# Start-up constants and early TensorE work, the transpose-and-split helpers on VectorE, and the placement of the convolution taps

A Trainium2 kernel in raw Bass, reviewed for correctness before it was run.

## The reference

~~~python
import math
import jax, jax.numpy as jnp
from jax import lax
import numpy as np
D_MODEL = 2048
BATCH = 1
SEQ = 256
DEPTH = 1
CHUNK = 64
Q_BLOCK = 128
D_MIX = D_MODEL
M_HEADS = 4
M_DV = D_MIX // 2 // M_HEADS
M_DQK = M_DV // 2
M_QK = 2 * M_HEADS * M_DQK
CONV_W = 4
A_HEADS = 4
A_DV = D_MIX // 2 // A_HEADS
A_DQK = A_DV // 2
D_FF = -(-8 * D_MODEL // (3 * 256)) * 256
RMS_EPS = 1e-6
NEG = -1e30
IN_SIZES = (M_QK, M_HEADS * M_DV, M_HEADS * M_DV, M_HEADS, M_HEADS,
            A_HEADS * 2 * A_DQK, A_HEADS * 2 * A_DQK, A_HEADS * A_DV)
N_IN = sum(IN_SIZES)
kernel_name = 'hymba_mlstm_diffattn_block'
def rms_norm(x, g):
    xf = x.astype(jnp.float32)
    y = xf * lax.rsqrt(jnp.mean(xf * xf, axis=-1, keepdims=True) + RMS_EPS)
    return (y * g.astype(jnp.float32)).astype(x.dtype)
def causal_dwconv(x, w, b):
    c = x.shape[-1]
    y = lax.conv_general_dilated(x, w[:, None, :].astype(x.dtype), window_strides=(1,),
                                 padding=[(CONV_W - 1, 0)],
                                 dimension_numbers=('NWC', 'WIO', 'NWC'),
                                 feature_group_count=c)
    return y + b.astype(x.dtype)
def mlstm_chunkwise(q, k, v, i_pre, f_pre):
    B, H, S, dqk = q.shape
    dv = v.shape[-1]
    L = CHUNK
    NC = S // L
    f32 = jnp.float32
    qc = q.astype(f32).reshape(B, H, NC, L, dqk)
    kc = k.astype(f32).reshape(B, H, NC, L, dqk)
    vc = v.astype(f32).reshape(B, H, NC, L, dv)
    log_f = jax.nn.log_sigmoid(f_pre).reshape(B, H, NC, L)
    log_i = i_pre.reshape(B, H, NC, L)
    b = jnp.cumsum(log_f, axis=-1)
    g = b[..., -1]
    a = g[..., None] - b + log_i
    m_loc = jnp.max(a, axis=-1)
    w_loc = jnp.exp(a - m_loc[..., None])
    C_loc = jnp.einsum('bhcs,bhcsv,bhcsk->bhcvk', w_loc, vc, kc)
    n_loc = jnp.einsum('bhcs,bhcsk->bhck', w_loc, kc)
    def step(carry, inp):
        C, n, m = carry
        g_c, m_c, C_c, n_c = inp
        m_new = jnp.maximum(g_c + m, m_c)
        s_old = jnp.exp(g_c + m - m_new)
        s_loc = jnp.exp(m_c - m_new)
        C_new = s_old[..., None, None] * C + s_loc[..., None, None] * C_c
        n_new = s_old[..., None] * n + s_loc[..., None] * n_c
        return (C_new, n_new, m_new), (C, n, m)
    init = (jnp.zeros((B, H, dv, dqk), f32), jnp.zeros((B, H, dqk), f32),
            jnp.full((B, H), NEG, f32))
    xs = (jnp.moveaxis(g, 2, 0), jnp.moveaxis(m_loc, 2, 0),
          jnp.moveaxis(C_loc, 2, 0), jnp.moveaxis(n_loc, 2, 0))
    _, (C_prev, n_prev, m_prev) = lax.scan(step, init, xs)
    C_prev = jnp.moveaxis(C_prev, 0, 2)
    n_prev = jnp.moveaxis(n_prev, 0, 2)
    m_prev = jnp.moveaxis(m_prev, 0, 2)
    causal = jnp.tril(jnp.ones((L, L), dtype=bool))
    D = b[..., :, None] - b[..., None, :] + log_i[..., None, :]
    D = jnp.where(causal, D, NEG)
    inter_log = b + m_prev[..., None]
    m_t = jnp.maximum(inter_log, jnp.max(D, axis=-1))
    W = jnp.exp(D - m_t[..., None]) * jnp.einsum('bhctk,bhcsk->bhcts', qc, kc)
    s_inter = jnp.exp(inter_log - m_t)
    num = (jnp.einsum('bhcts,bhcsv->bhctv', W, vc)
           + s_inter[..., None] * jnp.einsum('bhcvk,bhctk->bhctv', C_prev, qc))
    den = W.sum(-1) + s_inter * jnp.einsum('bhck,bhctk->bhct', n_prev, qc)
    h = num / jnp.maximum(jnp.abs(den), jnp.exp(-m_t))[..., None]
    return h.reshape(B, H, S, dv).astype(v.dtype)
def diff_attention(q, k, v, lam):
    B, H, _, S, d = q.shape
    dv = v.shape[-1]
    nqb = S // Q_BLOCK
    scale = d ** -0.5
    k_chunk = jnp.arange(S) // CHUNK
    vf = v.astype(jnp.float32)
    qb = jnp.moveaxis(q.reshape(B, H, 2, nqb, Q_BLOCK, d), 3, 0)
    def block(args):
        q_blk, blk = args
        s = jnp.einsum('bhcqd,bhckd->bhcqk', q_blk, k).astype(jnp.float32) * scale
        q_chunk = (blk * Q_BLOCK + jnp.arange(Q_BLOCK)) // CHUNK
        mask = k_chunk[None, :] <= q_chunk[:, None]
        p = jax.nn.softmax(jnp.where(mask, s, NEG), axis=-1)
        attn = p[:, :, 0] - lam * p[:, :, 1]
        return jnp.einsum('bhqk,bhkv->bhqv', attn, vf)
    out = lax.map(block, (qb, jnp.arange(nqb)))
    return jnp.moveaxis(out, 0, 2).reshape(B, H, S, dv).astype(v.dtype)
def mixer(h, layer_idx, w_in, conv_w, conv_b, i_bias, f_bias, m_norm_w, q_norm_w, k_norm_w,
          lambda_q1, lambda_k1, lambda_q2, lambda_k2, a_norm_w, w_out):
    B, S, _ = h.shape
    f32 = jnp.float32
    split_idx = np.cumsum(IN_SIZES)[:-1].tolist()
    proj = h @ w_in
    m_qk, m_v, m_o, m_i, m_f, a_q, a_k, a_v = jnp.split(proj, split_idx, axis=-1)
    def heads(t, d):
        return t.reshape(B, S, -1, d).transpose(0, 2, 1, 3)
    m_qk = jax.nn.silu(causal_dwconv(m_qk, conv_w, conv_b))
    m_q, m_k = jnp.split(m_qk, 2, axis=-1)
    m_q = heads(m_q, M_DQK)
    m_k = heads(m_k, M_DQK) * (M_DQK ** -0.5)
    m_v = heads(m_v, M_DV)
    i_pre = (m_i.astype(f32) + i_bias.astype(f32)).transpose(0, 2, 1)
    f_pre = (m_f.astype(f32) + f_bias.astype(f32)).transpose(0, 2, 1)
    hm = mlstm_chunkwise(m_q, m_k, m_v, i_pre, f_pre)
    hm = rms_norm(hm.transpose(0, 2, 1, 3), m_norm_w).reshape(B, S, -1) * jax.nn.sigmoid(m_o)
    a_q = rms_norm(a_q.reshape(B, S, A_HEADS, 2, A_DQK), q_norm_w).transpose(0, 2, 3, 1, 4)
    a_k = rms_norm(a_k.reshape(B, S, A_HEADS, 2, A_DQK), k_norm_w).transpose(0, 2, 3, 1, 4)
    a_v = heads(a_v, A_DV)
    lam_init = 0.8 - 0.6 * math.exp(-0.3 * layer_idx)
    lam = (jnp.exp(jnp.sum(lambda_q1.astype(f32) * lambda_k1.astype(f32)))
           - jnp.exp(jnp.sum(lambda_q2.astype(f32) * lambda_k2.astype(f32))) + lam_init)
    ha = diff_attention(a_q, a_k, a_v, lam)
    ha = (rms_norm(ha.transpose(0, 2, 1, 3), a_norm_w) * (1.0 - lam_init)).reshape(B, S, -1)
    return jnp.concatenate([hm, ha.astype(hm.dtype)], axis=-1) @ w_out
def swiglu(h, w_gate, w_up, w_down):
    return (jax.nn.silu(h @ w_gate) * (h @ w_up)) @ w_down
def setup_inputs(seed: int = 0) -> dict:
    key = jax.random.key(seed)
    ks = jax.random.split(key, 20)
    f32 = jnp.float32
    def nrm(k, shape, scale):
        return jax.random.normal(k, shape, f32) * scale
    return {
        'x': nrm(ks[0], (BATCH, SEQ, D_MODEL), 1.0),
        'norm1_w': 1.0 + nrm(ks[1], (DEPTH, D_MODEL), 0.02),
        'w_in': nrm(ks[2], (DEPTH, D_MODEL, N_IN), D_MODEL ** -0.5),
        'conv_w': nrm(ks[3], (DEPTH, CONV_W, M_QK), CONV_W ** -0.5),
        'conv_b': nrm(ks[4], (DEPTH, M_QK), 0.02),
        'i_bias': nrm(ks[5], (DEPTH, M_HEADS), 0.1),
        'f_bias': jnp.linspace(3.0, 6.0, M_HEADS, dtype=f32)[None, :] + nrm(ks[6], (DEPTH, M_HEADS), 0.1),
        'm_norm_w': 1.0 + nrm(ks[7], (DEPTH, M_HEADS, M_DV), 0.02),
        'q_norm_w': 1.0 + nrm(ks[8], (DEPTH, A_DQK), 0.02),
        'k_norm_w': 1.0 + nrm(ks[9], (DEPTH, A_DQK), 0.02),
        'lambda_q1': nrm(ks[10], (DEPTH, A_DQK), 0.1),
        'lambda_k1': nrm(ks[11], (DEPTH, A_DQK), 0.1),
        'lambda_q2': nrm(ks[12], (DEPTH, A_DQK), 0.1),
        'lambda_k2': nrm(ks[13], (DEPTH, A_DQK), 0.1),
        'a_norm_w': 1.0 + nrm(ks[14], (DEPTH, A_HEADS, A_DV), 0.02),
        'w_out': nrm(ks[15], (DEPTH, D_MIX, D_MODEL), D_MIX ** -0.5),
        'norm2_w': 1.0 + nrm(ks[16], (DEPTH, D_MODEL), 0.02),
        'w_gate': nrm(ks[17], (DEPTH, D_MODEL, D_FF), D_MODEL ** -0.5),
        'w_up': nrm(ks[18], (DEPTH, D_MODEL, D_FF), D_MODEL ** -0.5),
        'w_down': nrm(ks[19], (DEPTH, D_FF, D_MODEL), D_FF ** -0.5),
    }
def reference(x, norm1_w, w_in, conv_w, conv_b, i_bias, f_bias, m_norm_w, q_norm_w, k_norm_w,
              lambda_q1, lambda_k1, lambda_q2, lambda_k2, a_norm_w, w_out, norm2_w,
              w_gate, w_up, w_down):
    for l in range(DEPTH):
        h = rms_norm(x, norm1_w[l])
        x = x + mixer(h, l, w_in[l], conv_w[l], conv_b[l], i_bias[l], f_bias[l], m_norm_w[l],
                      q_norm_w[l], k_norm_w[l], lambda_q1[l], lambda_k1[l], lambda_q2[l],
                      lambda_k2[l], a_norm_w[l], w_out[l])
        h = rms_norm(x, norm2_w[l])
        x = x + swiglu(h, w_gate[l], w_up[l], w_down[l])
    return x
_drawn_inputs = setup_inputs
def setup_inputs(seed=0):
    import zlib
    import numpy as np
    out = dict(_drawn_inputs(seed))
    spreads = {}
    factors = {'conv_b': 8.0,
     'i_bias': 8.0,
     'm_norm_w': 8.0,
     'q_norm_w': 4.743,
     'k_norm_w': 4.469,
     'a_norm_w': 5.546,
     'norm2_w': 4.558}
    for name, (base, spread) in spreads.items():
        noise = np.random.default_rng([zlib.crc32(name.encode()), seed]).standard_normal(out[name].shape)
        drawn = base * np.exp(spread * noise) if base else spread * noise
        out[name] = __import__('jax').numpy.asarray(drawn.astype(out[name].dtype))
    for name, factor in factors.items():
        out[name] = (out[name] * factor).astype(out[name].dtype)
    return out
~~~

## The kernel before

This version passed the check below.

Parts that the change does not touch are left out, as marked.

~~~python
import math
from contextlib import ExitStack
import numpy as np
import concourse.bass as bass
from concourse import mybir
F32 = mybir.dt.float32
F32R = mybir.dt.float32r
ALU = mybir.AluOpType
ACT = mybir.ActivationFunctionType
AX = mybir.AxisListType
P = 128
SEQ = 256
TT = SEQ // P
D = 2048
KT = D // P
D_FF = 5632
KF = D_FF // P
NG = 512
CH = 2 * NG
HEADS = 4
DQK = 128
DV = 256
CONV_W = 4
EPS = 1e-6
NEG = -1e30
LAM_INIT = 0.8 - 0.6 * math.exp(-0.3 * 0)
SCALE = DQK ** -0.5
RAW = 4
SPLIT = 4
C_MQK, C_MV, C_MO, C_IF = 0, 1024, 2048, 3072
C_AQ, C_AK, C_AV = 3080, 4104, 5128
G_AQ, G_AK, G_AV, G_MQ, G_MK, G_MV, G_MO = 0, 2, 4, 6, 7, 8, 10
IN_COLS = [C_AQ + NG * g for g in range(6)] + [NG * g for g in range(6)]
GC = KT // 2
IN_CHUNKS = len(IN_COLS) * GC
OUT0 = IN_CHUNKS
OUT_GROUPS = D // NG
FF0 = OUT0 + OUT_GROUPS * GC
FF_SLICES = D_FF // NG
FF_CHUNKS = 2 * GC
DOWN0 = FF0 + FF_SLICES * FF_CHUNKS
R_N1, R_N2, R_MN, R_AN, R_CW, R_CB, R_QN, R_KN, R_LAM = 0, 16, 32, 40, 48, 80, 88, 89, 90
N_PAR = 94
AT_PAR, AT_GATES, AT_ROWS, AT_COLS = 5, 14, 18, 28
AT_SCORE = [39 + 5 * h for h in range(HEADS)]
AT_PT = [p + 4 for p in AT_SCORE]
AT_PV = [p + 5 for p in AT_SCORE]
AT_Y = [p + 7 for p in AT_SCORE]
AT_CONV = [GC * (G_MQ + 1) + 7, GC * (G_MK + 1) + 7]
CONV_STEPS = (0, 2, 3)
AT_MS = [73 + 4 * h for h in range(HEADS)]
AT_MPV = [p + 4 for p in AT_MS]
AT_MY = [94, 99]
LAG = 3
def hybrid_block_kernel(nc, x, norm1_w, w_in, conv_w, conv_b, i_bias, f_bias, m_norm_w, q_norm_w,
                        k_norm_w, lambda_q1, lambda_k1, lambda_q2, lambda_k2, a_norm_w, w_out,
                        norm2_w, w_gate, w_up, w_down, out):
    ctx = ExitStack()
    with ctx:
        def sb(name, shape, dt=F32, stack=ctx, parts=P):
            return stack.enter_context(nc.sbuf_tensor(name, [parts] + shape, dt))
        def sem(name):
            return ctx.enter_context(nc.semaphore(name))
        res = sb("res", [TT, D])
        act_hi = sb("act_hi", [KT, SEQ], F32R)
        act_lo = sb("act_lo", [KT, SEQ], F32R)
        w_raw = sb("w_raw", [RAW, CH])
        w_hi = sb("w_hi", [SPLIT, CH], F32R)
        w_lo = sb("w_lo", [SPLIT, CH], F32R)
        stage = sb("stage", [TT, NG])
        scaled = sb("scaled", [TT, NG])
        gated = sb("gated", [TT, NG])
        ident = sb("ident", [P])
# ... lines 74 to 158 left out
        acc = [ctx.enter_context(nc.psum_tensor(f"acc{i}", [P, NG], F32)) for i in range(4)]
        aux = [ctx.enter_context(nc.psum_tensor(f"aux{i}", [P, NG], F32)) for i in range(4)]
# ... lines 161 to 164 left out
        acc_free = sem("acc_free")
        x_landed = [sem(f"x_landed{b}") for b in range(4)]
        par_landed = sem("par_landed")
        par2_landed = sem("par2_landed")
        wif_landed = sem("wif_landed")
        bias_landed = sem("bias_landed")
        zeroed = sem("zeroed")
        const_ready = sem("const_ready")
        ident_ready = sem("ident_ready")
        ones_ready = sem("ones_ready")
        par_turned = sem("par_turned")
        par_ready = sem("par_ready")
        turned = sem("turned")
        scaled_ready = sem("scaled_ready")
        turn_hi = sem("turn_hi")
        turn_lo = sem("turn_lo")
        x_squared = sem("x_squared")
        x_tot = sem("x_tot")
        x_root = sem("x_root")
# ... lines 184 to 254 left out
        def _(sp):
            def load(n, src, slot, wait=True):
                if wait:
                    sp.wait_ge(lo_done, n - (RAW - 1))
# ... lines 259 to 270 left out
            with sp.Fori(1, FF_SLICES + 1) as i:
                for c in range(FF_CHUNKS):
                    w = wgate_t if c < GC else wup_t
                    k = 2 * (c % GC)
                    load(i * FF_CHUNKS + (FF0 - FF_CHUNKS + c), w[:, k:k + 2, bass.ds(i * NG - NG, NG)], c % RAW)
# ... lines 276 to 278 left out
                        load(i * RAW + (DOWN0 + p * KF - RAW + k),
                             wdown_t[:, bass.ds(i * RAW + (k - RAW), 1), CH * p:CH * (p + 1)], k)
            for j in range(8):
                col, t = NG * (j // 2), j % 2
                sp.wait_ge(out_ready, j + 1)
                sp.dma_start(out_t[:, t, col:col + NG], res[:, t, col:col + NG]).then_inc(out_stored, 16)
            sp.wait_ge(out_stored, 16 * 8)
        @block.gpsimd
        def _(pool):
            pool.memset(ones[:], 1.0).then_inc(ones_ready, 1)
            pool.memset(ident[:], 0.0).then_inc(zeroed, 1)
            pool.wait_ge(zeroed, 1)
            pool.affine_select(out=ident[:], in_=ident[:], compare_op=ALU.not_equal, fill=1.0, base=0,
                               pattern=[[-1, P]], channel_multiplier=1).then_inc(ident_ready, 1)
            pool.memset(causal[:], 0.0).then_inc(zeroed, 1)
            pool.memset(chunk_mask[:], 0.0).then_inc(zeroed, 1)
            pool.memset(select[:], 0.0).then_inc(zeroed, 1)
            pool.memset(zero_row[:], 0.0).then_inc(const_ready, 1)
            pool.memset(mv[:, :, :, DV:DV + 1], 1.0).then_inc(const_ready, 1)
            pool.memset(eps, EPS).then_inc(const_ready, 1)
            pool.memset(one_col, 1.0).then_inc(const_ready, 1)
            pool.wait_ge(zeroed, 4)
            pool.affine_select(out=causal[:, 0:P], in_=causal[:, 0:P], compare_op=ALU.is_ge, fill=NEG,
                               base=0, pattern=[[1, P]], channel_multiplier=-1).then_inc(const_ready, 1)
            pool.affine_select(out=chunk_mask[:], in_=chunk_mask[:], compare_op=ALU.is_ge, fill=NEG,
                               base=-64, pattern=[[0, 2], [0, 64]], channel_multiplier=1).then_inc(const_ready, 1)
            pool.affine_select(out=select[:], in_=select[:], compare_op=ALU.not_equal, fill=1.0, base=0,
                               pattern=[[-1, HEADS], [0, P]], channel_multiplier=1).then_inc(const_ready, 1)
            rows = [(norm2_w[0], R_N2), (m_norm_w[0].rearrange("h d -> (h d)"), R_MN),
                    (a_norm_w[0].rearrange("h d -> (h d)"), R_AN),
                    (conv_w[0].rearrange("j c -> (j c)"), R_CW), (conv_b[0], R_CB),
                    (q_norm_w[0], R_QN), (k_norm_w[0], R_KN), (lambda_q1[0], R_LAM),
                    (lambda_q2[0], R_LAM + 1), (lambda_k1[0], R_LAM + 2), (lambda_k2[0], R_LAM + 3)]
            for src, r in rows:
                n = src.shape[0] // P
                pool.dma_start(par_rows2[r - R_N2:r - R_N2 + n, :],
                               src.rearrange("(r c) -> r c", c=P)).then_inc(par2_landed, 16)
            pool.dma_start(w_if[:], win_t[:, :, C_IF:C_IF + 8]).then_inc(wif_landed, 16)
            pool.dma_start(bias_if[:, 0:1], i_bias[0].rearrange("(h o) -> h o", o=1)).then_inc(bias_landed, 16)
            pool.dma_start(bias_if[:, 1:2], f_bias[0].rearrange("(h o) -> h o", o=1)).then_inc(bias_landed, 16)
        CONSTS = 7
        parts = (slice(0, P), slice(P, P + SEQ))
        @block.tensor
        def _(pe):
            def chunk(n, slot, banks, kts, width, hi, lo, first, last, by_bank=False):
                pe.wait_ge(lo_done, n + 1)
                for j in range(width):
                    for kk, k in enumerate(kts):
                        cols = slice(NG * (kk * width + j), NG * (kk * width + j + 1))
                        for t in range(TT):
                            tok = slice(P * t, P * (t + 1))
                            bank = banks[t][j]
                            pe.matmul(bank[:], hi[:, k, tok], w_lo[:, slot, cols],
                                      start=first and kk == 0, stop=False)
                            pe.matmul(bank[:], lo[:, k, tok], w_hi[:, slot, cols], start=False, stop=False)
                            mm = pe.matmul(bank[:], hi[:, k, tok], w_hi[:, slot, cols], start=False,
                                           stop=last and kk == len(kts) - 1)
                            if by_bank:
                                mm.then_inc(bank_done, 1)
                if not by_bank:
                    mm.then_inc(chunk_used, 1)
            def turn(src, banks, done):
                for t in range(TT):
                    for b in range(4):
                        mm = pe.transpose(banks[t][:, P * b:P * (b + 1)], src[:, t, P * b:P * (b + 1)], ident[:])
                    mm.then_inc(done, 1)
            def warm_up(times):
                for _ in range(times):
                    pe.matmul(acc[2][:, 0:P], ones[:], ones[:], start=True, stop=True)
            def turn_x(b):
                pe.wait_ge(x_landed[b], 16)
                if b >= 2:
                    pe.wait_ge(turn_lo, 2 * (b - 1))
                turn(res[:, :, NG * b:NG * (b + 1)], aux[2 * (b % 2):2 * (b % 2) + 2], turned)
            def gates():
                pe.wait_ge(wif_lo, 1)
                pe.wait_ge(const_ready, CONSTS)
                pe.wait_ge(turn_lo, 8)
                for t in range(TT):
                    o = aux[2][:, 16 * t:16 * t + 16]
                    for k in range(KT):
                        a, b = act_hi[:, k, P * t:P * (t + 1)], act_lo[:, k, P * t:P * (t + 1)]
                        pe.matmul(o, a, w_if_parts[:, k, :], start=(k == 0), stop=False)
                        pe.matmul(o[:, 0:8], b, w_if_parts[:, k, 0:8], start=False, stop=(k == KT - 1))
                pe.matmul(aux[2][:, 32:34], ones[:], lam_prod, start=True, stop=True).then_inc(gates_done, 1)
            def gate_rows():
                pe.wait_ge(gates_read, 1)
# ... lines 366 to 396 left out
            def attend(h):
# ... lines 398 to 404 left out
                pe.matmul(aux[3][:, DV:2 * DV], a_turn[:, 2 * P:3 * P], av[:, 1, v],
                          start=False, stop=True).then_inc(pv_done, 1)
            def turn_y(h):
                pe.wait_ge(y_scaled, h + 1)
# ... lines 409 to 413 left out
            def turn_mqk(j):
                pe.wait_ge(stage_ready, 10 + 2 * j)
                if j == 0:
                    pe.wait_ge(exped, HEADS)
                else:
                    pe.wait_ge(conv_done, j)
                for b in range(HEADS):
# ... lines 421 to 424 left out
            def lstm_scores(h):
                if h == 0:
                    pe.wait_ge(silu_done, 2)
                else:
                    pe.wait_ge(mw_ready, h)
                pe.matmul(aux[0][:, 0:SEQ], mk[:, h, 0:P], mq[:, h, :], start=True, stop=True)
                pe.matmul(aux[0][:, SEQ:SEQ + P], mk[:, h, P:SEQ], mq[:, h, P:SEQ], start=True, stop=True)
                pe.matmul(aux[1][:, 0:SEQ], select[:, h, :], neg_run[:], start=True,
                          stop=True).then_inc(m_scored, 1)
            def lstm_attend(h):
                pe.wait_ge(mw_ready, h + 1)
                pe.wait_ge(mv_ready, 2 * (h // 2 + 1))
                if h == 0:
                    pe.wait_ge(y_mul, HEADS)
                else:
                    pe.wait_ge(mnum_read, 2 * h)
                    pe.wait_ge(msq_done, h)
                pe.matmul(aux[2][:, 0:DV + 1], m_w[:, 0:P], mv[:, 0, h, :], start=True, stop=True)
                pe.matmul(aux[3][:, 0:DV + 1], m_w[:, P:2 * P], mv[:, 0, h, :], start=True, stop=False)
                pe.matmul(aux[3][:, 0:DV + 1], m_w[:, 2 * P:3 * P], mv[:, 1, h, :], start=False,
                          stop=True).then_inc(mpv_done, 1)
            pe.wait_ge(ones_ready, 1)
            warm_up(8)
            pe.wait_ge(ident_ready, 1)
            pe.wait_ge(par_landed, 16)
            pe.transpose(acc[3][:, 0:R_N2], par_rows[:], ident[0:R_N2, 0:R_N2]).then_inc(par_turned, 1)
            turn_x(0)
            warm_up(5)
            turn_x(1)
            warm_up(3)
            for n in range(IN_CHUNKS):
                g, c = n // GC, n % GC
                if c == 0 and g >= 2:
                    pe.wait_ge(acc_free, g - 1)
                if g == 0 and c % 2 == 0:
                    pe.wait_ge(turn_lo, c + 2)
                banks = acc[2 * (g % 2):2 * (g % 2) + 2]
                chunk(n, n % SPLIT, [[b] for b in banks], (2 * c, 2 * c + 1), 1, act_hi, act_lo,
                      c == 0, c == GC - 1)
                if n in (0, 2):
                    turn_x(2 + n // 2)
                if n == AT_PAR:
                    pe.wait_ge(par2_landed, 16 * 11)
                    pe.wait_ge(turn_lo, 6)
                    pe.transpose(aux[0][:, 0:N_PAR - R_N2], par_rows2[:],
                                 ident[0:N_PAR - R_N2, 0:N_PAR - R_N2]).then_inc(par_turned, 1)
                if n == AT_GATES:
                    gates()
# ... lines 473 to 476 left out
                if 1 <= g <= 4 and c == LAG:
                    pe.wait_ge(stage_ready, 2 * g)
                    if g >= 2:
                        pe.wait_ge(qk_out, 2 * (g - 1))
                    else:
                        pe.wait_ge(par_ready, 2)
                    turn(stage, aux[0:2], qk_turned)
# ... lines 484 to 501 left out
            for n in range(OUT0, FF0):
# ... lines 503 to 508 left out
                if g == 0 and c == 4:
                    pe.wait_ge(turn_lo, 10)
                if g == 0 and c == 6:
                    pe.wait_ge(turn_lo, 12)
                k = (2 * c + KT // 2) % KT
                banks = acc[2 * (g % 2):2 * (g % 2) + 2]
                chunk(n, n % SPLIT, [[b] for b in banks], (k, k + 1), 1, y_hi, y_lo, c == 0, c == GC - 1)
                if n == AT_MY[1]:
                    pe.wait_ge(stage_ready, 16)
                    pe.wait_ge(turn_lo, 10)
                    turn(stage, aux[0:2], turned)
                if g >= 1 and c == LAG:
                    pe.wait_ge(x1_ready, 2 * g)
                    pe.wait_ge(turn_lo, 10 + 2 * g)
                    turn(res[:, :, NG * (g - 1):NG * g], aux[0:2], turned)
            def ff_slice(i, first):
                n = i * FF_CHUNKS + FF0
                for c in range(FF_CHUNKS):
# ... lines 527 to 534 left out
                    if first and c in (0, 2, 4, 6):
                        pe.wait_ge(turn_lo, 14 + c)
                    banks = acc[0:2] if c < GC else acc[2:4]
                    k = 2 * (c % GC)
                    chunk(n + c, c % SPLIT, [[b] for b in banks], (k, k + 1), 1, act_hi, act_lo,
                          c % GC == 0, c % GC == GC - 1)
                    if c == LAG and first:
                        pe.wait_ge(x1_ready, 8)
                        pe.wait_ge(turn_lo, 18)
                        turn(res[:, :, NG * 3:NG * 4], aux[0:2], turned)
                    if c == LAG and not first:
# ... lines 546 to 550 left out
            ff_slice(0, True)
            pe.wait_ge(turn_lo, 20)
            with pe.Fori(1, FF_SLICES) as i:
                ff_slice(i, False)
# ... lines 555 to 568 left out
        def _(act):
# ... lines 570 to 574 left out
            def split_hi(n, slot):
                act.wait_ge(raw_landed[slot], 16 * (n // RAW + 1))
                if n >= SPLIT:
                    act.wait_ge(chunk_used, n - (SPLIT - 1))
                act.activation(w_hi[:, slot, :], w_raw[:, slot, :], ACT.Copy).then_inc(hi_done, 1)
            def split_hi_from(start, ahead, c):
                act.wait_ge(raw_landed[c % RAW], ahead * (16 // RAW) + 16 * ((start + c) // RAW + 1))
                act.wait_ge(chunk_used, ahead + (start + c - (SPLIT - 1)))
                act.activation(w_hi[:, c % SPLIT, :], w_raw[:, c % RAW, :], ACT.Copy).then_inc(hi_done, 1)
            def turned_hi(dst, j, t):
                act.wait_ge(scaled_ready, j)
                act.activation(dst, scaled[:, t, :].rearrange("p (k s) -> p k s", k=4),
                               ACT.Copy).then_inc(turn_hi, 1)
            act.dma_start(par_rows[R_N1:R_N1 + KT, :], norm1_w[0].rearrange("(r c) -> r c", c=P)).then_inc(par_landed, 16)
            def x_hi(b):
                for t in range(TT):
# ... lines 591 to 601 left out
            def small_work(n):
# ... lines 603 to 607 left out
                if n == 8:
                    act.wait_ge(x_tot, 1)
                    act.wait_ge(const_ready, CONSTS)
                    act.activation(root, tot, ACT.Sqrt, bias=eps, scale=1.0 / D).then_inc(x_root, 1)
                if n == 9:
# ... lines 613 to 615 left out
                if 1 <= g <= 4 and c == LAG - 1:
                    act.wait_ge(chunk_used, g * GC)
                    banks = acc[2 * ((g - 1) % 2):2 * ((g - 1) % 2) + 2]
                    for t in range(TT):
                        act.activation(gated[:, t, :], banks[t][:], ACT.Square).then_inc(squared, 1)
                if 1 <= g <= 4 and c == LAG:
                    act.wait_ge(qk_var, g)
# ... lines 623 to 631 left out
                if 5 <= g <= 10 and c == LAG - 1:
                    act.wait_ge(chunk_used, g * GC)
                    banks = acc[2 * ((g - 1) % 2):2 * ((g - 1) % 2) + 2]
                    for t in range(TT):
# ... lines 636 to 638 left out
                        elif g - 1 < G_MV:
                            dst, src, done = stage[:, t, :], banks[t][:], stage_ready
                            act.wait_ge(y_turned, 3 if g - 1 == G_MQ else 4)
                        else:
                            o = 2 * (g - 1 - G_MV)
# ... lines 644 to 656 left out
                for h in range(HEADS):
# ... lines 658 to 690 left out
                    if n == AT_Y[h] + LAG:
                        act.wait_ge(y_mul, h + 1)
                        act.activation(y_hi[:, 8 + 2 * h:10 + 2 * h, :],
                                       scaled[:, 0, :].rearrange("p (k s) -> p k s", k=2),
                                       ACT.Copy).then_inc(y_hi_done, 1)
                if g in (G_MQ + 1, G_MK + 1) and c == 2 * LAG:
                    j = g - G_MQ - 1
                    act.wait_ge(m_turned, j + 1)
                    if j:
                        act.wait_ge(silu_done, j)
                    for b in range(HEADS):
                        act.activation(conv[:, b, :], aux[b // 2][:, SEQ * (b % 2):SEQ * (b % 2 + 1)],
                                       ACT.Identity, bias=par[:, R_CB + 4 * j + b:R_CB + 4 * j + b + 1],
                                       scale=par[:, R_CW + 24 + 4 * j + b:R_CW + 24 + 4 * j + b + 1]
                                       ).then_inc(conv_first, 1)
                if n - CONV_STEPS[-1] in AT_CONV:
                    j = AT_CONV.index(n - CONV_STEPS[-1])
                    act.wait_ge(conv_done, j + 1)
                    act.activation((mk if j else mq)[:], conv[:], ACT.Silu).then_inc(silu_done, 1)
                for h in range(HEADS):
                    if n == AT_MS[h] + LAG + 1:
                        act.wait_ge(m_masked, h + 1)
                        if h:
                            act.wait_ge(mw_ready, h)
                        act.activation(m_exp[:, 0:SEQ], m_arg[:, 0:SEQ], ACT.Exp, bias=a_col[:, h:h + 1])
                        act.activation(m_exp[:, SEQ:SEQ + P], m_arg[:, SEQ:SEQ + P], ACT.Exp,
# ... lines 717 to 728 left out
                if n in (AT_MY[0] - 1, AT_MY[1] - 1):
                    j = int(n > AT_MY[0])
                    act.wait_ge(chunk_used, (G_MO + j + 1) * GC)
                    if j:
# ... lines 733 to 754 left out
            def gate(i, first):
# ... lines 756 to 758 left out
                for t in range(TT):
                    act.activation(gated[:, t, :], acc[t][:], ACT.Silu, scale=r2[:, t:t + 1]).then_inc(gate_act, 1)
            par_copy(0)
            for n in range(FF0):
# ... lines 763 to 770 left out
            def ff_slice(i, first):
                for c in range(FF_CHUNKS):
# ... lines 773 to 781 left out
                    if c == GC + LAG - 1:
                        if first:
                            act.wait_ge(r2_ready, 1)
                        gate(i, first)
            ff_slice(0, True)
            with act.Fori(1, FF_SLICES) as i:
                ff_slice(i, False)
            for c in range(2 * SPLIT):
                split_hi(DOWN0 + c, c % SPLIT)
                if c == 2 * LAG:
                    hidden_hi(FF_SLICES)
            with act.Fori(2, 2 * KF // SPLIT) as i:
                for c in range(SPLIT):
                    split_hi_from(DOWN0, i * SPLIT, c)
        @block.vector
        def _(dve):
            steps = [0]
            def then(*instructions):
                for ins in instructions:
                    steps[0] += 1
                    ins.then_inc(dve_step, 1)
                dve.wait_ge(dve_step, steps[0])
            def split_lo(n, slot):
                dve.wait_ge(hi_done, n + 1)
                dve.tensor_tensor(w_lo[:, slot, :], w_raw[:, slot, :], w_hi[:, slot, :].bitcast(F32),
                                  ALU.subtract).then_inc(lo_done, 1)
            counts = {"scaled": 0}
            def turned_out(banks, w, hi, lo, between=None):
                if counts["scaled"]:
                    dve.wait_ge(turn_lo, counts["scaled"])
                for t in range(TT):
                    dve.wait_ge(turned, counts["scaled"] + t + 1)
                    weights = par[:, w:w + 4].unsqueeze(2).to_broadcast([P, 4, P])
                    dve.tensor_tensor(scaled[:, t, :].rearrange("p (k s) -> p k s", k=4),
                                      banks[t][:].rearrange("p (k s) -> p k s", k=4), weights,
                                      ALU.mult).then_inc(scaled_ready, 1)
                if between:
                    between()
                for t in range(TT):
                    counts["scaled"] += 1
                    dve.wait_ge(turn_hi, counts["scaled"])
                    tok = slice(P * t, P * (t + 1))
                    dve.tensor_tensor(lo[:, :, tok], scaled[:, t, :].rearrange("p (k s) -> p k s", k=4),
                                      hi[:, :, tok].bitcast(F32), ALU.subtract).then_inc(turn_lo, 1)
            def x_block(b, between=None):
                turned_out(aux[2 * (b % 2):2 * (b % 2) + 2], R_N1 + 4 * b,
                           act_hi[:, 4 * b:4 * b + 4, :], act_lo[:, 4 * b:4 * b + 4, :], between)
            def small_work(n):
                g, c = n // GC, n % GC
                if n in (1, 3, 5):
                    x_block((n + 1) // 2)
                if n == 8:
                    dve.wait_ge(x_squared, 8)
                    dve.tensor_reduce(tot, ss_x, AX.X, ALU.add).then_inc(x_tot, 1)
                    dve.wait_ge(x_root, 1)
                    then(dve.reciprocal(r1, root))
                    dve.scalar_tensor_tensor(out=r1sq, in0=r1, scalar=1.0 / DQK, in1=r1, op0=ALU.mult,
                                             op1=ALU.mult).then_inc(r1_ready, 1)
                if n == 9:
                    dve.wait_ge(par_ready, 2)
# ... lines 842 to 845 left out
                if 1 <= g <= 4 and c == LAG - 1:
# ... lines 847 to 851 left out
                    for t in range(TT):
                        v = dve.tensor_scalar(qk_v[:, 4 * t:4 * t + 4], qk_ss[:, 4 * t:4 * t + 4],
                                              r1sq[:, t:t + 1], None, ALU.mult)
                    v.then_inc(qk_var, 1)
                if 1 <= g <= 4 and c == LAG + 1:
# ... lines 857 to 906 left out
                for h in range(HEADS):
                    if n == AT_SCORE[h] + LAG:
# ... lines 909 to 913 left out
                        then(dve.tensor_reduce(a_max[:, 0:2], t0, AX.X, ALU.max),
                             dve.tensor_reduce(a_max[:, 2:4], t1, AX.X, ALU.max))
                        dve.tensor_scalar(a_nmax, a_max, -SCALE, None, ALU.mult).then_inc(maxed, 1)
                    if n == AT_SCORE[h] + LAG + 1:
                        dve.wait_ge(exped, h + 1)
                        then(dve.reciprocal(a_rec, a_sum))
                        then(*[dve.tensor_scalar(a_mix[:, t:t + 1], a_rec[:, 2 * t + 1:2 * t + 2], neg_lam,
                                                 None, ALU.mult) for t in range(TT)])
                        then(*[dve.tensor_scalar(a_tmp[:, parts[t]], probs[:, 1, parts[t]], a_mix[:, t:t + 1],
                                                 None, ALU.mult) for t in range(TT)])
                        if h:
                            dve.wait_ge(mat_turned, h)
# ... lines 926 to 930 left out
                    if n == AT_PV[h] + 2:
                        dve.wait_ge(y_squared, h + 1)
                        then(dve.reciprocal(y_rec, y_root))
                        dve.tensor_scalar(y_f, y_rec, 1.0 - LAM_INIT, None, ALU.mult).then_inc(y_factor, 1)
                    if n == AT_Y[h] + LAG:
                        dve.wait_ge(y_turned, h + 1)
                        w = par[:, R_AN + 2 * h:R_AN + 2 * h + 2].unsqueeze(2).to_broadcast([P, 2, SEQ])
                        dve.tensor_tensor(scaled[:, 0, :].rearrange("p (k s) -> p k s", k=2),
                                          aux[3][:].rearrange("p (k s) -> p k s", k=2), w,
                                          ALU.mult).then_inc(y_mul, 1)
                        dve.wait_ge(y_hi_done, h + 1)
                        ks = slice(8 + 2 * h, 10 + 2 * h)
                        dve.tensor_tensor(y_lo[:, ks, :], scaled[:, 0, :].rearrange("p (k s) -> p k s", k=2),
                                          y_hi[:, ks, :].bitcast(F32), ALU.subtract).then_inc(y_lo_done, 1)
                for j, start in enumerate(AT_CONV):
                    if n - start in CONV_STEPS:
                        shift = CONV_STEPS.index(n - start) + 1
                        for b in range(HEADS):
                            if shift == 1:
                                dve.wait_ge(conv_first, 4 * j + 2 * (b // 2) + 2)
                            w = R_CW + 8 * (CONV_W - 1 - shift) + 4 * j + b
                            o = SEQ * (b % 2)
                            tap = dve.scalar_tensor_tensor(
                                out=conv[:, b, shift:SEQ], in0=aux[b // 2][:, o:o + SEQ - shift],
                                scalar=par[:, w:w + 1], in1=conv[:, b, shift:SEQ], op0=ALU.mult, op1=ALU.add)
                            if shift < CONV_W - 1:
                                steps[0] += 1
                                tap.then_inc(dve_step, 1)
                        if shift < CONV_W - 1:
                            dve.wait_ge(dve_step, steps[0])
                    if n == start + CONV_STEPS[-1]:
                        tap.then_inc(conv_done, 1)
                for h in range(HEADS):
                    if n == AT_MS[h] + LAG:
                        dve.wait_ge(m_scored, h + 1)
                        dve.tensor_tensor(m_arg[:, 0:SEQ], aux[1][:, 0:SEQ], causal[:], ALU.add)
                        dve.tensor_tensor(m_arg[:, SEQ:SEQ + P], aux[1][:, P:SEQ], causal[:, 0:P],
                                          ALU.add).then_inc(m_masked, 1)
                    if n == AT_MS[h] + LAG + 1:
                        dve.wait_ge(m_exped, h + 1)
# ... lines 971 to 992 left out
                if n in (AT_MY[0] - 1, AT_MY[1] - 1):
                    j = int(n > AT_MY[0])
                    if j:
                        dve.wait_ge(turned, 10)
                    else:
                        dve.wait_ge(m_turned, 2)
                    for t in range(TT):
                        dve.wait_ge(sig_done, 2 * j + t + 1)
                        for b in range(2):
                            h = 2 * j + b
                            s = dve.scalar_tensor_tensor(
                                out=stage[:, t, DV * b:DV * (b + 1)], in0=m_num[:, t, h, 0:DV],
                                scalar=m_rec[:, 4 * t + h:4 * t + h + 1], in1=gated[:, t, DV * b:DV * (b + 1)],
                                op0=ALU.mult, op1=ALU.mult)
                        s.then_inc(stage_ready, 1)
                if n in (AT_MY[0] + LAG, AT_MY[1] + LAG):
                    j = int(n > AT_MY[0] + LAG)
                    turned_out(aux[0:2], R_MN + 4 * j, y_hi[:, 4 * j:4 * j + 4, :], y_lo[:, 4 * j:4 * j + 4, :])
            def free_group(n):
                g, c = n // GC, n % GC
                if 1 <= g <= len(IN_COLS) and c == LAG + 2:
                    last = {G_AQ: (stage_ready, 2), G_AQ + 1: (stage_ready, 4), G_AK: (stage_ready, 6),
                            G_AK + 1: (stage_ready, 8), G_AV: (av_ready, 2), G_AV + 1: (av_ready, 4),
                            G_MQ: (stage_ready, 10), G_MK: (stage_ready, 12), G_MV: (mv_ready, 2),
                            G_MV + 1: (mv_ready, 4), G_MO: (sig_done, 2), G_MO + 1: (sig_done, 4)}[g - 1]
                    dve.wait_ge(*last)
                    dve.sem_inc(acc_free, 1)
            def x1_group(g):
                dve.wait_ge(chunk_used, OUT0 + (g + 1) * GC)
                for t in range(TT):
                    r = res[:, t, NG * g:NG * (g + 1)]
                    dve.tensor_tensor(r, r, acc[2 * (g % 2) + t][:], ALU.add).then_inc(x1_ready, 1)
            def x1_block(g):
                turned_out(aux[0:2], R_N2 + 4 * g, act_hi[:, 4 * g:4 * g + 4, :], act_lo[:, 4 * g:4 * g + 4, :])
            def hidden(i):
                dve.wait_ge(chunk_used, i * FF_CHUNKS + FF0)
                dve.wait_ge(gate_act, i * 2)
                for t in range(TT):
                    dve.scalar_tensor_tensor(out=stage[:, t, :], in0=acc[2 + t][:], scalar=r2[:, t:t + 1],
                                             in1=gated[:, t, :], op0=ALU.mult, op1=ALU.mult).then_inc(hid_ready, 1)
            def hidden_lo(i):
                for t in range(TT):
                    dve.wait_ge(hid_hi_done, i * 2 + (t - 1))
                    ks, tok = bass.ds(i * 4 - 4, 4), slice(P * t, P * (t + 1))
                    dve.tensor_tensor(hid_lo[:, ks, tok], aux[t][:].rearrange("p (k s) -> p k s", k=4),
                                      hid_hi[:, ks, tok].bitcast(F32), ALU.subtract).then_inc(hid_lo_done, 1)
            for n in range(FF0):
                if n == 0:
                    dve.wait_ge(par_ready, 1)
                    x_block(0, lambda: split_lo(0, 0))
                else:
                    split_lo(n, n % SPLIT)
                small_work(n)
                free_group(n)
                if n > OUT0 + GC and (n - OUT0) % GC == LAG - 1:
                    x1_group((n - OUT0) // GC - 1)
                if n > OUT0 + GC and (n - OUT0) % GC == 2 * LAG:
                    x1_block((n - OUT0) // GC - 1)
            def ff_slice(i, first):
                for c in range(FF_CHUNKS):
                    split_lo(i * FF_CHUNKS + (FF0 + c), c % SPLIT)
                    if first and c == LAG - 1:
                        x1_group(3)
# ... lines 1056 to 1064 left out
                    if not first and c == 2 * LAG:
                        hidden_lo(i)
            ff_slice(0, True)
            with dve.Fori(1, FF_SLICES) as i:
                ff_slice(i, False)
            def output(p):
                banks = [[acc[0], acc[1], aux[2], aux[3]], [acc[2], acc[3], aux[0], aux[1]]][p]
                for j in range(4):
                    if p:
# ... lines 1074 to 1077 left out
                    r = res[:, t, col:col + NG]
                    dve.tensor_tensor(r, r, banks[j][:], ALU.add).then_inc(out_ready, 1)
            for c in range(2 * SPLIT):
                split_lo(DOWN0 + c, c % SPLIT)
# ... lines 1082 to 1096 left out
_INS = ['x', 'norm1_w', 'w_in', 'conv_w', 'conv_b', 'i_bias', 'f_bias', 'm_norm_w', 'q_norm_w', 'k_norm_w',
        'lambda_q1', 'lambda_k1', 'lambda_q2', 'lambda_k2', 'a_norm_w', 'w_out', 'norm2_w', 'w_gate',
        'w_up', 'w_down']
def kernel(**inputs):
# ... lines 1101 to 1104 left out
    for name in _INS:
        a = np.ascontiguousarray(inputs[name])
        arrays[f"in_{name}"] = a
        args.append(nc.dram_tensor(f"in_{name}", a.shape, mybir.dt.from_np(a.dtype), kind="ExternalInput").ap())
    args.append(nc.dram_tensor("out_0", (1, SEQ, D), F32, kind="ExternalOutput").ap())
# ... lines 1110 to 1113 left out
~~~

## The change

The version drops the dummy matmuls that TensorE ran before and between the first transposes, and counts the `ones` tile among the ordinary constants behind `const_ready`. The VectorE helper that scales a transposed block and forms its low part becomes two functions, so the split of the first weight chunk can sit between them without a callback. The three convolution taps run at three consecutive chunk steps, and the SiLU that follows runs one step earlier. The arithmetic is meant to stay the same.

~~~diff
--- before.py
+++ after.py
@@ -46,9 +46,8 @@
 AT_PT = [p + 4 for p in AT_SCORE]
 AT_PV = [p + 5 for p in AT_SCORE]
 AT_Y = [p + 7 for p in AT_SCORE]
 AT_CONV = [GC * (G_MQ + 1) + 7, GC * (G_MK + 1) + 7]
-CONV_STEPS = (0, 2, 3)
 AT_MS = [73 + 4 * h for h in range(HEADS)]
 AT_MPV = [p + 4 for p in AT_MS]
 AT_MY = [94, 99]
 LAG = 3
@@ -170,9 +169,8 @@
         bias_landed = sem("bias_landed")
         zeroed = sem("zeroed")
         const_ready = sem("const_ready")
         ident_ready = sem("ident_ready")
-        ones_ready = sem("ones_ready")
         par_turned = sem("par_turned")
         par_ready = sem("par_ready")
         turned = sem("turned")
         scaled_ready = sem("scaled_ready")
@@ -284,16 +282,16 @@
                 sp.dma_start(out_t[:, t, col:col + NG], res[:, t, col:col + NG]).then_inc(out_stored, 16)
             sp.wait_ge(out_stored, 16 * 8)
         @block.gpsimd
         def _(pool):
-            pool.memset(ones[:], 1.0).then_inc(ones_ready, 1)
             pool.memset(ident[:], 0.0).then_inc(zeroed, 1)
             pool.wait_ge(zeroed, 1)
             pool.affine_select(out=ident[:], in_=ident[:], compare_op=ALU.not_equal, fill=1.0, base=0,
                                pattern=[[-1, P]], channel_multiplier=1).then_inc(ident_ready, 1)
             pool.memset(causal[:], 0.0).then_inc(zeroed, 1)
             pool.memset(chunk_mask[:], 0.0).then_inc(zeroed, 1)
             pool.memset(select[:], 0.0).then_inc(zeroed, 1)
+            pool.memset(ones[:], 1.0).then_inc(const_ready, 1)
             pool.memset(zero_row[:], 0.0).then_inc(const_ready, 1)
             pool.memset(mv[:, :, :, DV:DV + 1], 1.0).then_inc(const_ready, 1)
             pool.memset(eps, EPS).then_inc(const_ready, 1)
             pool.memset(one_col, 1.0).then_inc(const_ready, 1)
@@ -315,9 +313,9 @@
                                src.rearrange("(r c) -> r c", c=P)).then_inc(par2_landed, 16)
             pool.dma_start(w_if[:], win_t[:, :, C_IF:C_IF + 8]).then_inc(wif_landed, 16)
             pool.dma_start(bias_if[:, 0:1], i_bias[0].rearrange("(h o) -> h o", o=1)).then_inc(bias_landed, 16)
             pool.dma_start(bias_if[:, 1:2], f_bias[0].rearrange("(h o) -> h o", o=1)).then_inc(bias_landed, 16)
-        CONSTS = 7
+        CONSTS = 8
         parts = (slice(0, P), slice(P, P + SEQ))
         @block.tensor
         def _(pe):
             def chunk(n, slot, banks, kts, width, hi, lo, first, last, by_bank=False):
@@ -341,11 +339,8 @@
                 for t in range(TT):
                     for b in range(4):
                         mm = pe.transpose(banks[t][:, P * b:P * (b + 1)], src[:, t, P * b:P * (b + 1)], ident[:])
                     mm.then_inc(done, 1)
-            def warm_up(times):
-                for _ in range(times):
-                    pe.matmul(acc[2][:, 0:P], ones[:], ones[:], start=True, stop=True)
             def turn_x(b):
                 pe.wait_ge(x_landed[b], 16)
                 if b >= 2:
                     pe.wait_ge(turn_lo, 2 * (b - 1))
@@ -442,17 +437,13 @@
                 pe.matmul(aux[2][:, 0:DV + 1], m_w[:, 0:P], mv[:, 0, h, :], start=True, stop=True)
                 pe.matmul(aux[3][:, 0:DV + 1], m_w[:, P:2 * P], mv[:, 0, h, :], start=True, stop=False)
                 pe.matmul(aux[3][:, 0:DV + 1], m_w[:, 2 * P:3 * P], mv[:, 1, h, :], start=False,
                           stop=True).then_inc(mpv_done, 1)
-            pe.wait_ge(ones_ready, 1)
-            warm_up(8)
             pe.wait_ge(ident_ready, 1)
             pe.wait_ge(par_landed, 16)
             pe.transpose(acc[3][:, 0:R_N2], par_rows[:], ident[0:R_N2, 0:R_N2]).then_inc(par_turned, 1)
             turn_x(0)
-            warm_up(5)
             turn_x(1)
-            warm_up(3)
             for n in range(IN_CHUNKS):
                 g, c = n // GC, n % GC
                 if c == 0 and g >= 2:
                     pe.wait_ge(acc_free, g - 1)
@@ -702,10 +693,10 @@
                         act.activation(conv[:, b, :], aux[b // 2][:, SEQ * (b % 2):SEQ * (b % 2 + 1)],
                                        ACT.Identity, bias=par[:, R_CB + 4 * j + b:R_CB + 4 * j + b + 1],
                                        scale=par[:, R_CW + 24 + 4 * j + b:R_CW + 24 + 4 * j + b + 1]
                                        ).then_inc(conv_first, 1)
-                if n - CONV_STEPS[-1] in AT_CONV:
-                    j = AT_CONV.index(n - CONV_STEPS[-1])
+                if n in (AT_CONV[0] + 2, AT_CONV[1] + 2):
+                    j = int(n > AT_CONV[0] + 2)
                     act.wait_ge(conv_done, j + 1)
                     act.activation((mk if j else mq)[:], conv[:], ACT.Silu).then_inc(silu_done, 1)
                 for h in range(HEADS):
                     if n == AT_MS[h] + LAG + 1:
@@ -804,33 +795,34 @@
             def split_lo(n, slot):
                 dve.wait_ge(hi_done, n + 1)
                 dve.tensor_tensor(w_lo[:, slot, :], w_raw[:, slot, :], w_hi[:, slot, :].bitcast(F32),
                                   ALU.subtract).then_inc(lo_done, 1)
-            counts = {"scaled": 0}
-            def turned_out(banks, w, hi, lo, between=None):
-                if counts["scaled"]:
-                    dve.wait_ge(turn_lo, counts["scaled"])
-                for t in range(TT):
-                    dve.wait_ge(turned, counts["scaled"] + t + 1)
+            counts = {"turns": 0}
+            def weighted(banks, w):
+                if counts["turns"]:
+                    dve.wait_ge(turn_lo, counts["turns"])
+                for t in range(TT):
+                    dve.wait_ge(turned, counts["turns"] + t + 1)
                     weights = par[:, w:w + 4].unsqueeze(2).to_broadcast([P, 4, P])
                     dve.tensor_tensor(scaled[:, t, :].rearrange("p (k s) -> p k s", k=4),
                                       banks[t][:].rearrange("p (k s) -> p k s", k=4), weights,
                                       ALU.mult).then_inc(scaled_ready, 1)
-                if between:
-                    between()
-                for t in range(TT):
-                    counts["scaled"] += 1
-                    dve.wait_ge(turn_hi, counts["scaled"])
+            def weighted_lo(hi, lo):
+                for t in range(TT):
+                    counts["turns"] += 1
+                    dve.wait_ge(turn_hi, counts["turns"])
                     tok = slice(P * t, P * (t + 1))
                     dve.tensor_tensor(lo[:, :, tok], scaled[:, t, :].rearrange("p (k s) -> p k s", k=4),
                                       hi[:, :, tok].bitcast(F32), ALU.subtract).then_inc(turn_lo, 1)
-            def x_block(b, between=None):
-                turned_out(aux[2 * (b % 2):2 * (b % 2) + 2], R_N1 + 4 * b,
-                           act_hi[:, 4 * b:4 * b + 4, :], act_lo[:, 4 * b:4 * b + 4, :], between)
+            def x_weighted(b):
+                weighted(aux[2 * (b % 2):2 * (b % 2) + 2], R_N1 + 4 * b)
+            def x_lo(b):
+                weighted_lo(act_hi[:, 4 * b:4 * b + 4, :], act_lo[:, 4 * b:4 * b + 4, :])
             def small_work(n):
                 g, c = n // GC, n % GC
                 if n in (1, 3, 5):
-                    x_block((n + 1) // 2)
+                    x_weighted((n + 1) // 2)
+                    x_lo((n + 1) // 2)
                 if n == 8:
                     dve.wait_ge(x_squared, 8)
                     dve.tensor_reduce(tot, ss_x, AX.X, ALU.add).then_inc(x_tot, 1)
                     dve.wait_ge(x_root, 1)
@@ -942,10 +934,10 @@
                         ks = slice(8 + 2 * h, 10 + 2 * h)
                         dve.tensor_tensor(y_lo[:, ks, :], scaled[:, 0, :].rearrange("p (k s) -> p k s", k=2),
                                           y_hi[:, ks, :].bitcast(F32), ALU.subtract).then_inc(y_lo_done, 1)
                 for j, start in enumerate(AT_CONV):
-                    if n - start in CONV_STEPS:
-                        shift = CONV_STEPS.index(n - start) + 1
+                    if n in (start, start + 1, start + 2):
+                        shift = n - start + 1
                         for b in range(HEADS):
                             if shift == 1:
                                 dve.wait_ge(conv_first, 4 * j + 2 * (b // 2) + 2)
                             w = R_CW + 8 * (CONV_W - 1 - shift) + 4 * j + b
@@ -957,9 +949,9 @@
                                 steps[0] += 1
                                 tap.then_inc(dve_step, 1)
                         if shift < CONV_W - 1:
                             dve.wait_ge(dve_step, steps[0])
-                    if n == start + CONV_STEPS[-1]:
+                    if n == start + 2:
                         tap.then_inc(conv_done, 1)
                 for h in range(HEADS):
                     if n == AT_MS[h] + LAG:
                         dve.wait_ge(m_scored, h + 1)
@@ -1006,9 +998,10 @@
                                 op0=ALU.mult, op1=ALU.mult)
                         s.then_inc(stage_ready, 1)
                 if n in (AT_MY[0] + LAG, AT_MY[1] + LAG):
                     j = int(n > AT_MY[0] + LAG)
-                    turned_out(aux[0:2], R_MN + 4 * j, y_hi[:, 4 * j:4 * j + 4, :], y_lo[:, 4 * j:4 * j + 4, :])
+                    weighted(aux[0:2], R_MN + 4 * j)
+                    weighted_lo(y_hi[:, 4 * j:4 * j + 4, :], y_lo[:, 4 * j:4 * j + 4, :])
             def free_group(n):
                 g, c = n // GC, n % GC
                 if 1 <= g <= len(IN_COLS) and c == LAG + 2:
                     last = {G_AQ: (stage_ready, 2), G_AQ + 1: (stage_ready, 4), G_AK: (stage_ready, 6),
@@ -1022,9 +1015,10 @@
                 for t in range(TT):
                     r = res[:, t, NG * g:NG * (g + 1)]
                     dve.tensor_tensor(r, r, acc[2 * (g % 2) + t][:], ALU.add).then_inc(x1_ready, 1)
             def x1_block(g):
-                turned_out(aux[0:2], R_N2 + 4 * g, act_hi[:, 4 * g:4 * g + 4, :], act_lo[:, 4 * g:4 * g + 4, :])
+                weighted(aux[0:2], R_N2 + 4 * g)
+                weighted_lo(act_hi[:, 4 * g:4 * g + 4, :], act_lo[:, 4 * g:4 * g + 4, :])
             def hidden(i):
                 dve.wait_ge(chunk_used, i * FF_CHUNKS + FF0)
                 dve.wait_ge(gate_act, i * 2)
                 for t in range(TT):
@@ -1038,11 +1032,12 @@
                                       hid_hi[:, ks, tok].bitcast(F32), ALU.subtract).then_inc(hid_lo_done, 1)
             for n in range(FF0):
                 if n == 0:
                     dve.wait_ge(par_ready, 1)
-                    x_block(0, lambda: split_lo(0, 0))
-                else:
-                    split_lo(n, n % SPLIT)
+                    x_weighted(0)
+                split_lo(n, n % SPLIT)
+                if n == 0:
+                    x_lo(0)
                 small_work(n)
                 free_group(n)
                 if n > OUT0 + GC and (n - OUT0) % GC == LAG - 1:
                     x1_group((n - OUT0) // GC - 1)
~~~

## The check

The check is the build for the chip, then a run in the instruction-level simulator with its race detector on. The run must end, and the outputs must be finite and agree with the reference within bounds. The ways it can end:

A. it passes
B. a data race: two accesses to the same memory (SBUF, PSUM or DRAM) that nothing orders, a PSUM bank conflict among them
C. a semaphore race: a wait that different increments can meet, or an increment or clear that is not ordered with a wait and can change what the wait sees
D. deadlock or hang: instructions wait on each other for ever, whether the build finds the cycle, the simulator stops, or the run times out
E. NaN or inf turns up in an output or on the way
F. wrong values: finite, but they differ from the reference by more than the check allows
G. a read of memory that was never written or still holds another tile's data, or an access out of bounds
H. the build refuses the kernel: no space, an operand or instruction that the hardware rules do not allow, or a check of the builder such as low-precision accumulation
I. the chip stops the program with an error

## The review, before the run

**Constants.** `ones` is now written by `pool.memset(ones[:], 1.0).then_inc(const_ready, 1)`.
- Increments of `const_ready` are ones, zero_row, the mv column, eps and one_col (5), plus the selects for causal, chunk_mask and select (3). That is 8, and `CONSTS = 8`.
- The visible TensorE reader of `ones` is the lambda matmul in `gates()`, after `pe.wait_ge(const_ready, CONSTS)`.
- The wait for 8 needs every increment, so no subset can satisfy it.
- `zeroed` still gets 4: ident, causal, chunk_mask and select. The wait for 1 comes before the other three memsets are issued.

**Removed matmuls.** They wrote only `acc[2][:, 0:P]`, and nothing read it. Group 1 opens that bank with `start=first and kk == 0`, so it needs no earlier contents. The parameter transpose into `acc[3]` still waits for `ident_ready` and `par_landed`. Group 1 cannot overwrite it early: chunk 0 waits for `turn_lo` 2, which follows `par_ready` 1 on VectorE.

**Helper split.** `weighted` waits for `turn_lo` at the count and `turned` at count + t + 1. `weighted_lo` raises the count once per t and waits for `turn_hi`. These are the old values. At n = 0 the order is `x_weighted(0)`, `split_lo(0, 0)`, `x_lo(0)`, as the callback gave. The other visible callers run the halves back to back.

**Convolution.** This place deserves the least trust, because work moves relative to the other engines. `AT_CONV` is [63, 71], so the taps run at 63, 64, 65 and 71, 72, 73. SiLU runs at 65 and 73, where it was at 66 and 74.
- Shift is n - start + 1, giving 1, 2, 3 as before. Each of the first two shifts still ends in `dve.wait_ge(dve_step, steps[0])`, so the in-place read and write of `conv` is ordered.
- `conv_done` is attached at start + 2, the last tap of shift 3. ScalarE waits for j + 1, with j = 0 at 65 and j = 1 at 73.
- Shift 1 waits for `conv_first` 4j + 2 and 4j + 4, so both ScalarE reads of a bank end before VectorE reads it.
- `turn_mqk(1)` overwrites aux[0] and aux[1] after `conv_done` 1. `lstm_scores(0)` does so after `silu_done` 2, which implies `conv_done` 2.
- ScalarE rewrites `conv` at n = 70 only after `silu_done` 1.

**Deadlock at the new steps.**
- At n = 64 VectorE first does the last head's y work (`AT_Y[3] + LAG` = 64). It waits for `y_turned` 4 from TensorE at 61 and `y_hi_done` 4 from ScalarE at 64. ScalarE's SiLU wait comes at 65, so there is no cycle.
- At n = 65 ScalarE waits for VectorE's step 65, which needs `hi_done` 66. The same-step dependence existed at 66, so it relies on nothing new about where `split_hi` stands.
- At n = 73 TensorE waits in `lstm_scores(0)` for `silu_done` 2. ScalarE waits for `conv_done` 2 from VectorE at 73, which needs `hi_done` 74. `split_hi(73)` needs `chunk_used` 70 and the load of chunk 73, which waits for `lo_done` 70, so the chain ends.
- `acc_free` is raised at c = 5 (n = 61 and 69) and needs `stage_ready` 10 and 12 from ScalarE at 58 and 66. The second lies behind ScalarE's new SiLU wait at 65, which VectorE's step 65 meets, so there is no cycle.

**Earlier write of mq.** Should mq share space with attention scratch, the write at 65 is still behind `y_mul` 4 on ScalarE at 64. That follows the last `turn_y` and so every `attend`.

**Numerics, shapes, space.** Tap order, operands and tile shapes are unchanged. Removing instructions takes no memory.

**Left open.** Omitted lines could name a removed helper, the old counter key or a literal 7 for `const_ready`. Such a line would appear in the diff if it had been adapted, and the visible code always writes `CONSTS`.

Chances: A 93%, B 2%, C 1%, D 1%, E 0.5%, F 1%, G 0.5%, H 1%, I 0%.

Forecast: A.

## The result

The version passed the check.

## Which parts matter

Each of these was run through the same check:

- the change without its part at lines 50 to 288 (from `CONV_STEPS = (0, 2, 3)`) of the kernel before: passed the check
- the change without its part at lines 296 to 347 (from `pool.memset(zero_row[:], 0.0).then_inc(const_ready, 1)`) of the kernel before: read memory that it had not written, or went out of bounds ("RuntimeError: Attempt to read data for sbuf tensor ones (id: 30) accessed memory that's uninitialized")

## Why

**The `ones` tile.** It now has one writer, `pool.memset(ones[:], 1.0).then_inc(const_ready, 1)`. The TensorE reader that can be seen is the lambda matmul in `gates()`, behind `pe.wait_ge(const_ready, CONSTS)`.

Five memsets and three `affine_select` instructions now raise `const_ready`, and `CONSTS = 8`. The wait needs every increment, so `ones` is written before the matmul reads it.

The two part-runs decide this place:
- Without the part at 296 to 347, the early memset is gone and the new one is missing, while `CONSTS` is 7 and the seven other increments meet it. The wait is satisfied, and the run stops on the `ones` tile as uninitialised. So the tile is still read, and without the moved memset it was not fully written by then.
- Without the part at 50 to 288, both memsets remain and the kernel passes. So the pass does not depend on dropping the early memset and `ones_ready`; that they are not needed is shown by the pass of the whole version.

A likely slip, not run, is to add the memset and leave `CONSTS` at 7. Seven of the eight increments would then meet the wait, so the count would no longer vouch for every constant.

**The dropped matmuls.** They wrote `acc[2][:, 0:P]`, which no printed line reads before group 1 opens the bank with `start=first and kk == 0`. The parameter transpose shares `acc[3]` with group 1. Chunk 0 waits for `turn_lo` 2. VectorE raises that only after `dve.wait_ge(par_ready, 1)`. If that increment marks the copy out of `acc[3]`, as the call `par_copy(0)` suggests (its body is left out), neither the dummy matmuls nor their time was needed as a guard.

**The two helpers.** `weighted` reads `counts["turns"]` and does not change it; `weighted_lo` raises it twice. Every printed caller pairs them, so the wait values are those of the old helper. At chunk 0 the order is still weighting, `split_lo(0, 0)`, low part.

A second `weighted` before the first `weighted_lo` would find its `turn_lo` and `turned` waits already met. It could overwrite `scaled` while ScalarE and the low part still need it (not run).

**The convolution.** `AT_CONV` is [63, 71], so the taps run at 63, 64, 65 and at 71, 72, 73.
- Each tap reads and writes `conv` in place. The first two shifts still end in `dve.wait_ge(dve_step, steps[0])`. The Trainium skill's VectorE page says that program order alone does not make such a read safe.
- `tap.then_inc(conv_done, 1)` moved with the third shift to `start + 2`. At `start + 3` no branch of the printed tap code would bind `tap` in that call, and the build would stop in Python (not run).
- ScalarE reads `conv` at 65 and 73 behind `act.wait_ge(conv_done, j + 1)`, and refills it for j = 1 behind `silu_done` 1.
- `turn_mqk(1)` overwrites the source banks behind `conv_done` 1, and `lstm_scores(0)` behind `silu_done` 2.
- The new SiLU step asks VectorE to reach the same step number. The old one at 66 and 74 did too, so `split_hi` need not run further ahead.

Moving the SiLU alone one step earlier, to 64, would make ScalarE wait for VectorE's step 65. That step needs `hi_done` 66, and whether `split_hi(65)` has been issued by then depends on lines left out (not run).

**Not settled.** No run isolates the helper split or the convolution. For those the evidence is the waits above and the two passing runs (the whole version and the one without the part at 50 to 288), which both contain them. No timing is shown.

## On a chip

The check shows no timing. The Trainium skill's TensorE page says that the array runs at 1.2 GHz until about 3.4 µs of sustained work, so dropping the dummy matmuls may leave more of the first chunks at the slow clock, which only a measured run would tell. No chip run is shown, so correctness there rests on the waits in the code.

## The review in hindsight

The forecast was right. The deciding steps were the count of `const_ready` (5 plus 3 against `CONSTS = 8`) and the step-by-step check of the taps at 63 to 65 and 71 to 73 against their waits. The run without the part at 296 to 347 shows that `ones` is still read, and that without the moved memset it is uninitialised.

The review gave the convolution the least trust. No run isolates it, so that ranking is neither confirmed nor refuted.

One argument is weak: "Such a line would appear in the diff if it had been adapted". The risk was a line that had not been adapted, for instance a left-out use of the old counter key or a literal 7. Such a line is exactly what a diff does not show. The better support was the second half of that sentence, that "the visible code always writes `CONSTS`". For the rest, the pass settles it.

## What to carry to other kernels

When a constant's initialisation moves under a shared semaphore, recount the increments against the wait, and check separately that every tile read behind the wait still has a writer. A run above met its count of seven and still read `ones` unwritten: a satisfied wait proves at most what its increments cover. When warm-up work is removed, look for real readers of the same tile before removing or moving its memset.
